# A change to a kernel

A Trainium2 kernel in Tile. Each change is traced through the code before it is run; then its result is given, and at the end why.

## The inputs

From the reference program:

~~~python
D_MODEL = 2048
BATCH = 1
SEQ = 256
DEPTH = 1
A_HEADS = 8
A_HEAD_DIM = 128
A_WIDTH = A_HEADS * A_HEAD_DIM
MOBA_BLOCK = 256
MOBA_TOPK = 3
MOBA_Q_CHUNK = 16
ROPE_THETA = 500000.0
ROPE_DIM = A_HEAD_DIM // 4
R_HEADS = 8
R_KEY_DIM = 128
R_VAL_DIM = 128
R_KWIDTH = R_HEADS * R_KEY_DIM
R_VWIDTH = R_HEADS * R_VAL_DIM
R_CHUNK = 64
N_BRANCH = 2
D_FF = 4 * D_MODEL
D_IN = 3 * A_WIDTH + 2 * R_KWIDTH + 2 * R_VWIDTH + N_BRANCH * D_MODEL
EPS = 1e-6
kernel_name = "hybrid_moba_hgrn2_gated_merge_block"
_drawn_inputs = setup_inputs
def setup_inputs(seed: int = 0) -> dict:
    key = jax.random.key(seed)
    ks = jax.random.split(key, 16)
    f32 = jnp.float32
    def nrm(k, shape, fan_in):
        return jax.random.normal(k, shape, f32) * (fan_in ** -0.5)
    def gain(k, shape):
        return 1.0 + 0.02 * jax.random.normal(k, shape, f32)
    return {
        "x": jax.random.normal(ks[0], (BATCH, SEQ, D_MODEL), f32),
        "w_in": nrm(ks[1], (DEPTH, D_MODEL, D_IN), D_MODEL),
        "b_gate": 0.02 * jax.random.normal(ks[2], (DEPTH, N_BRANCH, D_MODEL), f32),
        "attn_norm_g": gain(ks[3], (DEPTH, D_MODEL)),
        "q_norm_g": gain(ks[4], (DEPTH, A_HEAD_DIM)),
        "k_norm_g": gain(ks[5], (DEPTH, A_HEAD_DIM)),
        "hgrn_lb_logits": 0.5 * jax.random.normal(ks[6], (DEPTH + 1, R_KWIDTH), f32),
        "hgrn_out_norm_g": gain(ks[7], (DEPTH, R_VAL_DIM)),
        "w_up_a": nrm(ks[8], (DEPTH, A_WIDTH, D_MODEL), A_WIDTH),
        "w_up_r": nrm(ks[9], (DEPTH, R_VWIDTH, D_MODEL), R_VWIDTH),
        "w_out": nrm(ks[10], (DEPTH, D_MODEL, D_MODEL), D_MODEL),
        "mlp_norm_g": gain(ks[11], (DEPTH, D_MODEL)),
        "w_mlp1": nrm(ks[12], (DEPTH, D_MODEL, D_FF), D_MODEL),
        "w_mlp2": nrm(ks[13], (DEPTH, D_FF, D_MODEL), D_FF),
    }
def setup_inputs(seed=0):
    import zlib
    import numpy as np
    out = dict(_drawn_inputs(seed))
    spreads = {}
    factors = {'b_gate': 8.0,
     'attn_norm_g': 7.369,
     'q_norm_g': 8.0,
     'k_norm_g': 8.0,
     'hgrn_lb_logits': 2.976,
     'hgrn_out_norm_g': 31.956,
     'mlp_norm_g': 9.127}
    for name, (base, spread) in spreads.items():
        noise = np.random.default_rng([zlib.crc32(name.encode()), seed]).standard_normal(out[name].shape)
        drawn = base * np.exp(spread * noise) if base else spread * noise
        out[name] = jnp.asarray(drawn.astype(out[name].dtype))
    for name, factor in factors.items():
        out[name] = (out[name] * factor).astype(out[name].dtype)
    return out
~~~

## The kernel

This version passes the check below.

~~~python
from contextlib import ExitStack
import numpy as np
import concourse.bass as bass
import concourse.tile as tile
from concourse import mybir
from concourse._compat import with_exitstack
F32 = mybir.dt.float32
F32R = mybir.dt.float32r
I32 = mybir.dt.int32
AF = mybir.ActivationFunctionType
OP = mybir.AluOpType
AX = mybir.AxisListType
P = 128
T = 256
D = 2048
KD = D // P
NH = 8
FF = 8192
EPS = 1e-6
NEG = -1e30
UW = 2048
LEVELS = 8
WARM = 8
@with_exitstack
def layer_kernel(ctx: ExitStack, tc: tile.TileContext, xT, vecs, wv, wm, wg, wu, wo, w1, w2, cf, cm, out):
    nc = tc.nc
    cp = ctx.enter_context(tc.tile_pool(name="const", bufs=1))
    wp = ctx.enter_context(tc.tile_pool(name="weights", bufs=3))
    dp = ctx.enter_context(tc.tile_pool(name="spill", bufs=1, space=bass.MemoryType.DRAM))
    catp = ctx.enter_context(tc.tile_pool(name="cat", bufs=1))
    early = ExitStack()
    pool = {
        "g": early.enter_context(tc.tile_pool(name="gen", bufs=20)),
        "s": early.enter_context(tc.tile_pool(name="small", bufs=3)),
        "m": early.enter_context(tc.tile_pool(name="pmain", bufs=4, space=bass.MemoryType.PSUM)),
        "p": early.enter_context(tc.tile_pool(name="pside", bufs=4, space=bass.MemoryType.PSUM)),
    }
    cnt = [0]
    def uid(s):
        cnt[0] += 1
        return f"{s}_{cnt[0]}"
    def g4(s, shape=(P, 1024), dt=F32):
        return pool["g"].tile(list(shape), dt, tag="g", name=uid(s))
    def s1(s, dt=F32, n=256):
        return pool["s"].tile([P, n], dt, tag=f"s{n}", name=uid(s), bufs=6 if n == 256 else 3)
    def bank(s, where="p"):
        return pool[where].tile([P, 512], F32, tag="b", name=uid(s))
    units = []
    for u in range(16):
        units.append(wv[u])
    for u in range(40):
        units.append(wm[u])
    for u in range(16):
        units.append(wg[u])
    for u in range(16):
        units += [wm[40 + u], wu[u]]
    for u in range(16):
        units.append(wo[u])
    MLP = len(units)
    def rows(k, b):
        half, s, q = k // 8, k // 4 % 2, k % 4
        at = 32 * half + 8 * b
        w = w2[at : at + 8].rearrange("(u s) p f -> s p u f", s=2)[s]
        return w[:, :, q * 512 : (q + 1) * 512]
    split = {}
    raws = {}
    def pieces(u):
        n = 4 if u < 2 else 2 if u < 6 else 1
        w = UW // n
        return [slice(i * w, (i + 1) * w) for i in range(n)]
    def load(u):
        if u >= len(units) or u in raws:
            return
        raws[u] = wp.tile([P, UW], F32, tag="raw", name=f"raw{u}")
        for s in pieces(u):
            if u < 4:
                load_x(u, s)
            nc.sync.dma_start(raws[u][:, s], units[u][:, s])
    xr = []
    def load_x(c, s):
        if s.start == 0:
            xr.append(g4("xr", (P, 4, T)))
        if s.start % 1024 == 0:
            k = slice(s.start // 512, s.start // 512 + 2)
            nc.sync.dma_start(xr[c][:, k, :], xT[c][:, k, :])
    def two_parts(u):
        return [wp.tile([P, UW], F32R, tag=n, name=f"{n}{u}") for n in ("hi", "lo")]
    def cut(u):
        if u >= len(units):
            return
        raw = raws.pop(u)
        hi, lo = two_parts(u)
        for s in pieces(u):
            if u < 4:
                parts_of_x(range(4 * u + s.start // 512, 4 * u + s.stop // 512))
            nc.scalar.activation(hi[:, s], raw[:, s], AF.Copy)
            nc.vector.tensor_sub(lo[:, s], raw[:, s], hi[:, s].bitcast(F32))
        split[u] = (hi, lo)
    AHEAD = 2
    done = [0]
    later = []
    def ahead(u):
        if u < MLP:
            load(u)
            cut(u)
        elif u - MLP < len(later):
            split[u] = later[u - MLP][0]()
    def unit():
        u = done[0]
        done[0] += 1
        ahead(u + AHEAD)
        return split.pop(u)
    side = []
    budget = [0.0]
    def step(allow=2.8):
        budget[0] = min(allow, budget[0] + allow)
        for s in list(side[:2]):
            if budget[0] <= 0:
                break
            c = next(s, None)
            if c is None:
                side.remove(s)
            else:
                budget[0] -= c
    def drain():
        while side:
            for s in list(side):
                if next(s, None) is None:
                    side.remove(s)
    NV = 16 + 16 + 32 + 3 + 16
    vt = cp.tile([P, NV], F32, name="vt")
    nc.scalar.dma_start(vt, vecs)
    warm = pool["g"].tile([P, 512], F32R, tag="g", name="warm")
    nc.vector.memset(warm.bitcast(F32), 0.0)
    pwarm = bank("pwarm")
    for i in range(WARM):
        nc.tensor.matmul(pwarm, warm[:, :P], warm, start=True, stop=True)
    first = cp.tile([P, 1], F32, name="first")
    nc.scalar.activation(first, warm[:, :1].bitcast(F32), AF.Copy)
    for u in range(3):
        load(u)
    ident = cp.tile([P, P], F32, name="ident")
    ahead_consts = pool["s"].tile([P, 768], F32, name="consts", bufs=1)
    cmask = ahead_consts[:, :256]
    rope = ahead_consts[:32, 256:768]
    eye32 = cp.tile([P, 32], I32, name="eye32")
    left = cp.tile([P, 5, 16], I32, name="left")
    def load_consts():
        nc.sync.dma_start(ident, cf[:, :128])
        nc.sync.dma_start(cmask, cf[:, 128:384])
        nc.sync.dma_start(rope, cf[:32, 384:896])
        for b in range(4):
            r = slice(32 * b, 32 * b + 32)
            nc.sync.dma_start(eye32[r], cm[r, 32 * b : 32 * b + 32])
            m = cm[r, 128:].rearrange("p (v c) -> p v c", v=5)
            nc.sync.dma_start(left[r], m[:, :, 16 * b : 16 * b + 16])
    g_in = vt[:, 0:16]
    g_mlp = vt[:, 16:32]
    b_gate = vt[:, 32:64].rearrange("p (a k) -> p a k", a=2)
    g_q, g_k, g_o = (vt[:, 64 + i : 65 + i] for i in range(3))
    lbl = vt[:, 67:83].rearrange("p (a h) -> p a h", a=2)
    ones_r = cp.tile([P, P], F32R, name="ones_r")
    nc.vector.memset(ones_r.bitcast(F32), 1.0)
    ones = cp.tile([P, P], F32, name="ones")
    nc.vector.memset(ones, 1.0)
    eps_t = cp.tile([P, 1], F32, name="eps_t")
    nc.vector.memset(eps_t, EPS)
    lsc_t = cp.tile([P, 1], F32, name="lsc_t")
    nc.vector.memset(lsc_t, float(-0.5 * np.log(128.0)))
    xcat = catp.tile([P, KD, 512], F32R, tag="cat", name="xcat")
    def parts_of_x(ks):
        for k in ks:
            src = xr[k // 4][:, k % 4, :]
            nc.scalar.activation(xcat[:, k, :T], src, AF.Copy, scale=g_in[:, k : k + 1])
            nc.vector.scalar_tensor_tensor(
                xcat[:, k, T:], src, g_in[:, k : k + 1], xcat[:, k, :T].bitcast(F32), op0=OP.mult, op1=OP.subtract
            )
    for u in range(2):
        cut(u)
    def rms_rows(ps, dst, n):
        nc.scalar.activation(dst, ps, AF.Sqrt, scale=1.0 / n, bias=eps_t)
        nc.vector.reciprocal(dst, dst)
    rstd = cp.tile([P, T], F32, name="rstd")
    rcol = cp.tile([P, 2], F32, name="rcol")
    lb = cp.tile([P, 2, NH], F32, name="lb")
    def prepare():
        acc = g4("acc", (P, 4, T))
        for c in range(4):
            if c == 0:
                nc.scalar.activation(acc, xr[0], AF.Square)
            else:
                sq = g4("xsq", (P, 4, T))
                nc.scalar.activation(sq, xr[c], AF.Square)
                nc.vector.tensor_add(acc, acc, sq)
            if c % 2:
                yield 1.2 * c
        ssum = s1("ssum")
        nc.vector.tensor_reduce(ssum, acc.rearrange("p k t -> p t k"), axis=AX.X, op=OP.add)
        yield 1.2
        ps = bank("ps_ss")
        for t in range(2):
            nc.tensor.matmul(ps[:, t : t + 1], ssum[:, t * P : (t + 1) * P], ones[:, :1], start=True, stop=True)
        rms_rows(ps[:, :2], rcol, D)
        ps = bank("ps_ss")
        nc.tensor.matmul(ps[:, :T], ones, ssum, start=True, stop=True)
        rms_rows(ps[:, :T], rstd, D)
        yield 2.2
        lbm = cp.tile([P, NH], F32, name="lbm")
        lbe = cp.tile([P, 2, NH], F32, name="lbe")
        nc.vector.tensor_max(lbm, lbl[:, 0, :], lbl[:, 1, :])
        for i in range(2):
            nc.vector.tensor_sub(lbe[:, i, :], lbl[:, i, :], lbm)
        nc.scalar.activation(lbe, lbe, AF.Exp)
        nc.vector.tensor_add(lbm, lbe[:, 0, :], lbe[:, 1, :])
        nc.vector.reciprocal(lbm, lbm)
        nc.vector.tensor_mul(lb[:, 0, :], lbe[:, 0, :], lbm)
        nc.vector.tensor_scalar(lb[:, 1, :], lb[:, 0, :], -1.0, 1.0, op0=OP.mult, op1=OP.add)
        yield 1.0
    vv, ii = [[g4(n, (P, 1024)) for _ in range(2)] for n in ("v", "i")]
    def leave(c, pst):
        for t in range(2):
            dst = (vv if c < 2 else ii)[t][:, (c % 2) * 512 : (c % 2 + 1) * 512]
            nc.scalar.activation(dst, pst[t], AF.Copy, scale=rcol[:, t : t + 1])
    full = []
    for c in range(4):
        pst = [bank(f"pv{t}", "m") for t in range(2)]
        for q in range(4):
            hi, lo = unit()
            hi, lo = (x.rearrange("p (k f) -> p k f", k=4) for x in (hi, lo))
            for k in range(4):
                kk = 4 * q + k
                for t in range(2):
                    xh = xcat[:, kk, t * P : (t + 1) * P]
                    xl = xcat[:, kk, T + t * P : T + (t + 1) * P]
                    nc.tensor.matmul(pst[t], xh, hi[:, k, :], start=(kk == 0), stop=False)
                    nc.tensor.matmul(pst[t], xh, lo[:, k, :], start=False, stop=False)
                    nc.tensor.matmul(pst[t], xl, hi[:, k, :], start=False, stop=(kk == KD - 1))
            if c == 0 and q == 3:
                load_consts()
                side.append(prepare())
            step(3.6)
            if q == 3 and full:
                leave(*full.pop())
        full.append((c, pst))
    leave(*full.pop())
    def ws(parts, pst=None):
        pst = pst if pst is not None else bank("pw", "m")
        n = len(parts)
        for i, (h, l, cat) in enumerate(parts):
            nc.tensor.matmul(pst, h, cat, start=(i == 0), stop=False)
        for i, (h, l, cat) in enumerate(parts):
            nc.tensor.matmul(pst[:, T:], l, cat[:, :T], start=False, stop=(i == n - 1))
        return pst
    def unit_parts(hi, lo, cats, off=0):
        return [
            (hi[:, off + k * P : off + (k + 1) * P], lo[:, off + k * P : off + (k + 1) * P], c)
            for k, c in enumerate(cats)
        ]
    def summed(pst, dst):
        c = s1("cross")
        nc.scalar.activation(c, pst[:, T:], AF.Copy)
        nc.vector.tensor_add(dst, pst[:, :T], c)
    xcats = [xcat[:, k, :] for k in range(KD)]
    def project(dst):
        pst = ws(unit_parts(*unit(), xcats))
        s = s1("s")
        summed(pst, s)
        nc.vector.tensor_mul(dst, s, rstd)
    def to_parts(dst, src, lo_engine=None):
        nc.scalar.activation(dst[0], src, AF.Copy)
        nc.vector.tensor_sub(dst[1], src, dst[0].bitcast(F32))
    orc = [None] * NH
    oac = [None] * NH
    ro = [None] * 2
    def recur(g, q, f):
        sg = g4("rsg", (P, 4, T))
        nc.scalar.activation(sg, q, AF.Sigmoid)
        nc.scalar.activation(f, f, AF.Sigmoid)
        nc.vector.tensor_mul(q, q, sg)
        yield 1.2
        for h in range(4):
            hh = 4 * g + h
            nc.vector.tensor_scalar(
                f[:, h, :], f[:, h, :], lb[:, 1, hh : hh + 1], lb[:, 0, hh : hh + 1], op0=OP.mult, op1=OP.add
            )
        ks = g4("rks", (P, 4, T))
        nc.vector.tensor_scalar(ks, f, -1.0, 1.0, op0=OP.mult, op1=OP.add)
        sd = g4("rsd", (P, 8, P))
        nc.gpsimd.memset(sd, 0.0)
        near = s1("near").rearrange("p (i t) -> p i t", i=8)
        nc.gpsimd.memset(near, 0.0)
        yield 1.5
        pd = bank("pd")
        for h in range(4):
            for t in range(2):
                for b in range(4):
                    c = slice(t * P + 32 * b, t * P + 32 * b + 32)
                    i = 2 * h + t
                    nc.tensor.matmul(
                        pd[32 * b : 32 * b + 32, i * 32 : (i + 1) * 32], ks[:, h, c], q[:, h, c], start=True, stop=True
                    )
        nc.vector.copy_predicated(
            near,
            eye32[:, None, :].to_broadcast([P, 8, 32]),
            pd[:, :256].rearrange("p (i t) -> p i t", i=8),
        )
        qp = g4("rqp", (P, 4, T))
        nc.vector.tensor_mul(qp, q, f)
        yield 2.3
        sx = g4("rsx", (P, 4, P))
        tot = f.rearrange("p h t -> p (h t)")
        for lv in range(LEVELS):
            h2 = 1 << lv
            nb = P // (2 * h2)
            pd = bank("pd")
            if lv < 7:
                for h in range(4):
                    for t in range(2):
                        i = 2 * h + t
                        if lv < 5:
                            for b in range(4):
                                c = slice(t * P + 32 * b, t * P + 32 * b + 32)
                                rhs = qp[:, h, c].rearrange("p (n a j) -> p n a j", a=2, j=h2)[:, :, 1, :]
                                dst = pd[32 * b : 32 * b + 32, i * 16 : (i + 1) * 16]
                                nc.tensor.matmul(
                                    dst.rearrange("p (n j) -> p n j", j=h2), ks[:, h, c], rhs, start=True, stop=True
                                )
                            continue
                        for n in range(nb):
                            at = n * 2 * h2
                            c = t * P + at
                            nc.tensor.matmul(
                                pd[at : at + h2, i * h2 : (i + 1) * h2],
                                ks[:, h, c : c + h2], qp[:, h, c + h2 : c + 2 * h2], start=True, stop=True,
                            )
                if lv < 5:
                    mk = left[:, lv, :].rearrange("p (n j) -> p n j", j=h2)
                    dst = near.rearrange("p i (n a j) -> p i n a j", a=2, j=h2)[:, :, :, 1, :]
                    nc.vector.copy_predicated(
                        dst,
                        mk[:, None, :, :].to_broadcast([P, 8, 16 // h2, h2]),
                        pd[:, :128].rearrange("p (i n j) -> p i n j", i=8, j=h2),
                    )
                    if lv == 4:
                        for b in range(4):
                            r = slice(32 * b, 32 * b + 32)
                            nc.scalar.activation(sd[r, :, r], near[r], AF.Copy)
                else:
                    for n in range(nb):
                        at = n * 2 * h2
                        nc.scalar.activation(
                            sd[at : at + h2, :, at + h2 : at + 2 * h2],
                            pd[at : at + h2, : 8 * h2].rearrange("p (i j) -> p i j", i=8), AF.Copy,
                        )
                kv = ks.rearrange("p h (n a j) -> p (h n) a j", a=2, j=h2)
                qv = qp.rearrange("p h (n a j) -> p (h n) a j", a=2, j=h2)
                tv = tot.rearrange("p (n a) -> p n a", a=2)
                n = kv.shape[1]
                nc.vector.tensor_mul(kv[:, :, 0, :], kv[:, :, 0, :], tv[:, :, 1:2].to_broadcast([P, n, h2]))
                nc.vector.tensor_mul(qv[:, :, 1, :], qv[:, :, 1, :], tv[:, :, 0:1].to_broadcast([P, n, h2]))
                nt = pool["s"].tile([P, n], F32, tag="tot" if n > 256 else "tots", name=uid("tot"), bufs=2)
                nc.vector.tensor_mul(nt, tv[:, :, 0], tv[:, :, 1])
                tot = nt
                yield 2.2
            else:
                for h in range(4):
                    nc.tensor.matmul(
                        pd[:, h * P : (h + 1) * P], ks[:, h, :P], qp[:, h, P:], start=True, stop=True
                    )
                nc.scalar.activation(sx, pd.rearrange("p (h t) -> p h t", h=4), AF.Copy)
                yield 0.1
        o = g4("ro", (P, 4, T))
        for b in range(2):
            po = bank("po")
            for j in range(2):
                h = 2 * b + j
                hc = slice((4 * g + h) * P, (4 * g + h + 1) * P)
                nc.tensor.matmul(po[:, j * T : j * T + P], ii[0][:, hc], sd[:, 2 * h, :], start=True, stop=True)
                nc.tensor.matmul(po[:, j * T + P : (j + 1) * T], ii[0][:, hc], sx[:, h, :], start=True, stop=False)
                nc.tensor.matmul(
                    po[:, j * T + P : (j + 1) * T], ii[1][:, hc], sd[:, 2 * h + 1, :], start=False, stop=True
                )
            nc.scalar.activation(o[:, 2 * b : 2 * b + 2, :], po.rearrange("p (h t) -> p h t", h=2), AF.Copy)
        ro[g] = o
        yield 0.1
    def head_rms(x, log_scale=0.0):
        sq = g4("sq", (P, 4, T))
        nc.scalar.activation(sq, x, AF.Square)
        yield 0.1
        sh = g4("sqh", (P, 4, T), F32R)
        nc.scalar.activation(sh, sq, AF.Copy)
        sl = g4("sql", (P, 4, T), F32R)
        nc.vector.tensor_sub(sl, sq, sh.bitcast(F32))
        yield 1.2
        for b in range(2):
            pb = bank("pb")
            hs = slice(2 * b, 2 * b + 2)
            nc.tensor.matmul(pb, ones_r, sh[:, hs, :], start=True, stop=False)
            nc.tensor.matmul(pb, ones_r, sl[:, hs, :], start=False, stop=True)
            nc.scalar.activation(
                sq[:, hs, :], pb.rearrange("p (h t) -> p h t", h=2), AF.Ln, scale=1.0 / P, bias=eps_t
            )
        nc.scalar.activation(sq, sq, AF.Exp, scale=-0.5, bias=log_scale)
        yield 0.1
        return sq
    def recur_out(g, sg):
        o = ro[g]
        rs = yield from head_rms(o)
        nc.vector.scalar_tensor_tensor(o, o, g_o, rs, op0=OP.mult, op1=OP.mult)
        nc.vector.tensor_mul(o, o, sg)
        yield 2.3
        for b in range(2):
            oc = g4("orc", (P, 2, 512), F32R)
            to_parts((oc[:, :, :T], oc[:, :, T:]), o[:, 2 * b : 2 * b + 2, :])
            for j in range(2):
                orc[4 * g + 2 * b + j] = oc[:, j, :]
        yield 1.2
    shuf = [(i + 16) % 32 for i in range(32)]
    def rotate(x):
        r = pool["g"].tile([32, 4, T], F32, tag="g", name=uid("rot"))
        nc.vector.stream_shuffle(r, x[:32], shuf)
        nc.vector.tensor_mul(x[:32], x[:32], rope[:, None, :T].to_broadcast([32, 4, T]))
        yield 2.3
        nc.vector.tensor_mul(r, r, rope[:, None, T:].to_broadcast([32, 4, T]))
        nc.vector.tensor_add(x[:32], x[:32], r)
        yield 2.3
    def attend(g, q, k):
        rq = yield from head_rms(q, lsc_t)
        nc.vector.scalar_tensor_tensor(q, q, g_q, rq, op0=OP.mult, op1=OP.mult)
        yield 1.2
        yield from rotate(q)
        rk = yield from head_rms(k)
        nc.vector.scalar_tensor_tensor(k, k, g_k, rk, op0=OP.mult, op1=OP.mult)
        yield 1.2
        yield from rotate(k)
        nmx = pool["s"].tile([P, 8], F32, tag="c8", name=uid("nmx"), bufs=8)
        sm = pool["s"].tile([P, 8], F32, tag="c8", name=uid("sm"), bufs=8)
        pt = []
        l0 = g4("l0", (P, 4, P))
        l1 = g4("l1", (P, 4, T))
        for t, l in ((0, l0), (1, l1)):
            w = (t + 1) * P
            mk = cmask[:, T - w :]
            per = 512 // w
            for b in range(4 // per):
                pl = bank("pl")
                for j in range(per):
                    h = b * per + j
                    nc.tensor.matmul(
                        pl[:, j * w : (j + 1) * w], q[:, h, t * P : (t + 1) * P], k[:, h, :w], start=True, stop=True
                    )
                nc.vector.tensor_add(
                    l[:, b * per : (b + 1) * per, :],
                    pl.rearrange("p (h s) -> p h s", h=per),
                    mk[:, None, :].to_broadcast([P, per, w]),
                )
            c = slice(4 * t, 4 * t + 4)
            nc.vector.tensor_reduce(nmx[:, c], l, axis=AX.X, op=OP.max, negate=True)
            for h in range(4):
                i = 4 * t + h
                nc.scalar.activation(
                    l[:, h, :], l[:, h, :], AF.Exp, bias=nmx[:, i : i + 1], accum_out=sm[:, i : i + 1]
                )
            yield 1.5 * (t + 1)
            nc.vector.reciprocal(sm[:, c], sm[:, c])
            nc.vector.tensor_mul(l, l, sm[:, c][:, :, None].to_broadcast([P, 4, w]))
            yield 0.6 * (t + 1) + 0.2
            for s in range(t + 1):
                ptr = bank("ptr")
                for h in range(4):
                    nc.tensor.transpose(ptr[:, h * P : (h + 1) * P], l[:, h, s * P : (s + 1) * P], ident)
                d = g4("pt", (P, 4, P))
                nc.scalar.activation(d, ptr.rearrange("p (h t) -> p h t", h=4), AF.Copy)
                pt.append(d)
            yield 0.1
        for b in range(2):
            po = bank("po")
            for j in range(2):
                h = 2 * b + j
                hc = slice((4 * g + h) * P, (4 * g + h + 1) * P)
                nc.tensor.matmul(po[:, j * T : j * T + P], vv[0][:, hc], pt[0][:, h, :], start=True, stop=True)
                nc.tensor.matmul(po[:, j * T + P : (j + 1) * T], vv[0][:, hc], pt[1][:, h, :], start=True, stop=False)
                nc.tensor.matmul(po[:, j * T + P : (j + 1) * T], vv[1][:, hc], pt[2][:, h, :], start=False, stop=True)
            oc = g4("oac", (P, 2, 512), F32R)
            to_parts((oc[:, :, :T], oc[:, :, T:]), po.rearrange("p (h t) -> p h t", h=2))
            for j in range(2):
                oac[4 * g + 2 * b + j] = oc[:, j, :]
        yield 1.2
    for g in range(2):
        q = g4("rq", (P, 4, T))
        f = g4("rf", (P, 4, T))
        for d in (q, f):
            for h in range(4):
                project(d[:, h, :])
                step()
        side.append(recur(g, q, f))
    for g in range(2):
        sg = g4("sgr", (P, 4, T))
        for h in range(4):
            project(sg[:, h, :])
            step()
        nc.scalar.activation(sg, sg, AF.Sigmoid)
        side.append(recur_out(g, sg))
    for g in range(2):
        q = g4("aq", (P, 4, T))
        k = g4("ak", (P, 4, T))
        for d in (q, k):
            for h in range(4):
                project(d[:, h, :])
                step()
        side.append(attend(g, q, k))
    ga = []
    for j in range(KD):
        if j % 4 == 0:
            gt = g4("ga", (P, 4, T))
        project(gt[:, j % 4, :])
        ga.append(gt[:, j % 4, :])
        step()
    drain()
    mcat = []
    for j in range(KD):
        gr = s1("gr")
        project(gr)
        sig = nc.scalar.activation(gr, gr, AF.Sigmoid, bias=b_gate[:, 1, j : j + 1])
        with tc.issue_after(sig.ins):
            nc.scalar.activation(ga[j], ga[j], AF.Sigmoid, bias=b_gate[:, 0, j : j + 1])
        hi, lo = unit()
        pr = ws(unit_parts(hi, lo, orc, 1024))
        pa = ws(unit_parts(hi, lo, oac, 0))
        r = s1("r")
        summed(pr, r)
        nc.vector.tensor_mul(r, r, gr)
        a = s1("a")
        summed(pa, a)
        nc.vector.tensor_mul(a, a, ga[j])
        nc.vector.tensor_add(a, a, r)
        if j % 2 == 0:
            mt = g4("mcat", (P, 2, 512), F32R)
        to_parts((mt[:, j % 2, :T], mt[:, j % 2, T:]), a)
        mcat.append(mt[:, j % 2, :])
    x2cats = []
    EIGHTHS = 8
    LAST = EIGHTHS - 1
    ucat = {}
    usum = {}
    upart = {}
    pairs = {}
    sums = [[dp.tile([P, 512], F32, name=f"sum{h}{i}") for i in range(7)] for h in range(2)]
    def raw_of(name, src):
        if name[0] == "w":
            r = wp.tile([P, UW], F32, tag="raw", name=uid(name))
        else:
            r = pool["s"].tile([P, UW], F32, tag="raw2", name=uid(name), bufs=2)
        if len(src.shape) == 2:
            nc.sync.dma_start(r, src)
        else:
            nc.sync.dma_start(r.rearrange("p (u f) -> p u f", u=4), src)
        return r
    def halves(r):
        hi, lo = two_parts(uid("w"))
        nc.scalar.activation(hi, r, AF.Copy)
        nc.vector.tensor_sub(lo, r, hi.bitcast(F32))
        return hi, lo
    def s2(s):
        return pool["s"].tile([P, 2, T], F32, tag="s512", name=uid(s), bufs=4)
    def norm2():
        ps2 = bank("ps_ss2", "p")
        for t in range(2):
            nc.tensor.matmul(ps2[:, t : t + 1], acc2[:, t * P : (t + 1) * P], ones[:, :1], start=True, stop=True)
        nc.vector.tensor_scalar(rcol2, ps2[:, :2], 1.0 / D, EPS, op0=OP.mult, op1=OP.add)
        nc.vector.reciprocal(rcol2, rcol2)
    def first(c, j):
        def prep():
            return halves(raw_of("w1", w1[8 * c + j]))
        def run():
            if j == 0:
                ucat[c] = []
                usum[c] = [g4("uk", (P, 4, T)) for _ in range(2)]
            if j % 2 == 0:
                pairs[c] = pool["m"].tile([P, 2, 512], F32, tag="pair", name=uid("pu"), bufs=2)
            both = pairs[c]
            ws(unit_parts(*unit(), x2cats), both[:, j % 2, :])
            if c == 0 and j == 0:
                norm2()
            if j % 2 == 0:
                return
            cross = s2("cross")
            nc.scalar.activation(cross, both[:, :, T:], AF.Copy)
            t = s2("t")
            nc.vector.tensor_add(t, both[:, :, :T], cross)
            nc.scalar.activation(t, t, AF.Relu)
            u2 = usum[c][j // 4][:, j % 4 - 1 : j % 4 + 1, :]
            nc.scalar.activation(u2, t, AF.Square)
            ut = g4("ucat", (P, 2, 512), F32R)
            ucat[c].append(ut)
            to_parts((ut[:, :, :T], ut[:, :, T:]), u2)
            if j == 7 and c < LAST:
                side_sums(c)
        return prep, run
    def side_sums(c):
        (a1, a2), H = usum.pop(c), slice(0, P)
        L = slice(P, T)
        nc.vector.tensor_add(a2[:, :, L], a1[:, :, L], a2[:, :, L])
        nc.vector.tensor_sub(a1[:, :, L], a1[:, :, H], a1[:, :, L])
        nc.vector.tensor_sub(a1[:, :, H], a2[:, :, L], a1[:, :, H])
        nc.vector.tensor_sub(a2[:, :, H], a2[:, :, H], a1[:, :, H])
        parts = []
        for a in (a2, a1):
            h, l = (g4(n, (P, 4, T), F32R) for n in ("sh", "sl"))
            to_parts((h, l), a)
            parts.append((h, l))
        upart[c] = parts[::-1]
    def of_u(c, half, t):
        r = []
        for k in range(4 * half, 4 * half + 4):
            x = ucat[c][k // 2][:, k % 2, :]
            r.append((x[:, t * P : (t + 1) * P], x[:, T + t * P : T + (t + 1) * P]))
        return r
    def of_sum(c, half, t):
        h, l = upart[c][half]
        return [(h[:, k, t * P : (t + 1) * P], l[:, k, t * P : (t + 1) * P]) for k in range(4)]
    def rows_product(pst, stat, parts, begin, end):
        hi, lo = (w.rearrange("p (u k f) -> p k u f", u=4, k=4) for w in parts)
        for k, (xh, xl) in enumerate(stat):
            nc.tensor.matmul(pst, xh, hi[:, k], start=(begin and k == 0), stop=False)
            nc.tensor.matmul(pst, xh, lo[:, k], start=False, stop=False)
            nc.tensor.matmul(pst, xl, hi[:, k], start=False, stop=(end and k == 3))
    def seven(c, h):
        w = {}
        b1, b2 = 2 * h, 2 * h + 1
        def p_b11():
            w["b11"] = raw_of("b11", rows(2 * c, b1))
            return halves(w["b11"])
        def p_t1():
            w["b12"] = raw_of("b12", rows(2 * c, b2))
            nc.vector.tensor_sub(w["b11"], w["b12"], w["b11"])
            return halves(w["b11"])
        def p_t3():
            w["b22"] = raw_of("w22", rows(2 * c + 1, b2))
            nc.vector.tensor_sub(w["b12"], w["b22"], w["b12"])
            return halves(w["b12"])
        def p_b22():
            return halves(w["b22"])
        def p_t2():
            nc.vector.tensor_sub(w["b11"], w["b22"], w["b11"])
            return halves(w["b11"])
        def p_b21():
            w["b21"] = raw_of("b21", rows(2 * c + 1, b1))
            return halves(w["b21"])
        def p_t4():
            nc.vector.tensor_sub(w["b11"], w["b11"], w["b21"])
            return halves(w["b11"])
        def product(i, stat):
            def run():
                pst = bank(f"ps{i}", "p")
                rows_product(pst, stat(), unit(), True, True)
                r = pool["s"].tile([P, 512], F32, tag="stage", name=uid("stage"), bufs=4)
                nc.scalar.activation(r, pst, AF.Copy)
                if c == 0:
                    nc.gpsimd.dma_start(sums[h][i - 1], r)
                else:
                    nc.gpsimd.dma_start(sums[h][i - 1], r, accum_op=OP.add)
            return run
        return [
            (p_b11, product(1, lambda: of_u(c, 0, 0))),
            (p_t1, product(5, lambda: of_sum(c, 1, 1))),
            (p_t3, product(7, lambda: of_sum(c, 0, 1))),
            (p_b22, product(3, lambda: of_sum(c, 1, 0))),
            (p_t2, product(6, lambda: of_sum(c, 0, 0))),
            (p_b21, product(2, lambda: of_u(c, 1, 0))),
            (p_t4, product(4, lambda: of_u(c, 1, 1))),
        ]
    blocks = [[None] * 4 for _ in range(2)]
    back = []
    totals = {}
    def fetch():
        for h in range(2):
            tiles = [g4("back") for _ in range(4)]
            totals[h] = [t[:, i : i + 512] for t in tiles for i in (0, 512)][:7]
            for i in range(7):
                nc.gpsimd.dma_start(totals[h][i], sums[h][i])
        for i in range(4):
            t = g4("x2", (P, 4, T))
            nc.gpsimd.dma_start(t, kept[i])
            back.append(t)
    def combine(h):
        r1, r2, r3, r4, r5, r6, r7 = totals[h]
        nc.vector.tensor_add(r6, r1, r6)
        nc.vector.tensor_add(r1, r1, r2)
        nc.vector.tensor_add(r3, r3, r5)
        nc.vector.tensor_add(r3, r3, r6)
        nc.vector.tensor_add(r7, r7, r6)
        nc.vector.tensor_sub(r4, r7, r4)
        nc.vector.tensor_add(r5, r7, r5)
        for t, (x, y) in enumerate(((r1, r3), (r4, r5))):
            blocks[t][2 * h], blocks[t][2 * h + 1] = x, y
    def turn(b):
        for j in range(4):
            ptr = bank("pt", "p")
            for t in range(2):
                nc.tensor.transpose(ptr[:, t * P : (t + 1) * P], blocks[t][b][:, j * P : (j + 1) * P], ident)
            d = back[b][:, j, :]
            nc.vector.tensor_add(d, ptr[:, :T], d)
            (nc.scalar if j % 2 else nc.sync).dma_start(out[4 * b + j], d)
    ends = {}
    def closing(b, h):
        def prep():
            return halves(raw_of("w2", rows(2 * LAST + h, b)))
        def run():
            if h == 0:
                if b % 2 == 0:
                    two = pool["m"].tile([P, 2, 512], F32, tag="pair", name=uid("pz"), bufs=2)
                    ends[b] = [two[:, t, :] for t in range(2)]
                else:
                    ends[b] = [bank(f"pz{t}", "p") for t in range(2)]
            parts = unit()
            for t in range(2):
                rows_product(ends[b][t], of_u(LAST, h, t), parts, h == 0, h == 1)
            if b == 0 and h == 0:
                fetch()
            if h == 1:
                if b % 2 == 0:
                    combine(b // 2)
                for t in range(2):
                    d = blocks[t][b]
                    nc.vector.tensor_add(d, ends[b][t], d)
                    nc.scalar.activation(d, d, AF.Copy, scale=rcol2[:, t : t + 1])
            elif b > 0:
                turn(b - 1)
        return prep, run
    work = [first(0, j) for j in range(8)]
    for c in range(LAST):
        f = [first(c + 1, j) for j in range(8)]
        s7 = seven(c, 0) + seven(c, 1)
        for name in "fssfssfssfssfssfsfsfss":
            work.append((f if name == "f" else s7).pop(0))
    work += [closing(b, h) for b in range(4) for h in range(2)]
    later.extend(work)
    x2 = []
    for c in range(4):
        t = g4("x2", (P, 4, T))
        nc.gpsimd.dma_start(t, xT[c])
        x2.append(t)
    x2cat = catp.tile([P, KD, 512], F32R, tag="cat", name="x2cat")
    acc2 = cp.tile([P, T], F32, name="acc2")
    for j in range(KD):
        pst = ws(unit_parts(*unit(), mcat))
        d = x2[j // 4][:, j % 4, :]
        nc.vector.tensor_add(d, pst[:, :T], d)
        nc.vector.tensor_add(d, pst[:, T:], d)
        nc.scalar.activation(x2cat[:, j, :T], d, AF.Copy, scale=g_mlp[:, j : j + 1])
        nc.vector.scalar_tensor_tensor(
            x2cat[:, j, T:], d, g_mlp[:, j : j + 1], x2cat[:, j, :T].bitcast(F32), op0=OP.mult, op1=OP.subtract
        )
        if j == 0:
            nc.scalar.activation(acc2, d, AF.Square)
        else:
            sq = s1("sq2")
            nc.scalar.activation(sq, d, AF.Square)
            nc.vector.tensor_add(acc2, acc2, sq)
    rcol2 = cp.tile([P, 2], F32, name="rcol2")
    kept = dp.tile([4, P, 4, T], F32, name="kept")
    x2cats.extend(x2cat[:, k, :] for k in range(KD))
    for c in range(4):
        nc.gpsimd.dma_start(kept[c], x2[c])
    early.close()
    pool["g"] = ctx.enter_context(tc.tile_pool(name="gen2", bufs=16))
    pool["s"] = ctx.enter_context(tc.tile_pool(name="small2", bufs=3))
    pool["m"] = ctx.enter_context(tc.tile_pool(name="ppair", bufs=2, space=bass.MemoryType.PSUM))
    pool["p"] = ctx.enter_context(tc.tile_pool(name="pone", bufs=4, space=bass.MemoryType.PSUM))
    for _, run in work:
        run()
    turn(3)
def _consts():
    pos = np.arange(T, dtype=np.float32)
    inv = np.float32(500000.0) ** (-np.arange(0, 32, 2, dtype=np.float32) / np.float32(32))
    ang = (pos[:, None] * inv[None, :].astype(np.float32)).astype(np.float32)
    cos, sin = np.cos(ang).astype(np.float32).T, np.sin(ang).astype(np.float32).T
    cf = np.zeros((P, 896), np.float32)
    cf[:, :128] = np.eye(P, dtype=np.float32)
    i = np.arange(P)
    cf[:, 256:384] = np.where(i[None, :] <= i[:, None], 0.0, NEG)
    cf[:32, 384:640] = np.concatenate([cos, cos])
    cf[:32, 640:896] = np.concatenate([-sin, sin])
    cm = np.zeros((P, 128 + 5 * 64), np.int32)
    cm[:, :128] = np.eye(P)
    for lv in range(5):
        h = 1 << lv
        for c in range(64):
            b = (c // h) * 2 * h
            cm[b : b + h, 128 + 64 * lv + c] = 1
    return cf, cm
def _ws(w):
    k, f = w.shape
    return np.ascontiguousarray(w.reshape(k // P, P, f // P, P).transpose(2, 1, 0, 3))
def kernel(**inputs):
    import concourse.bacc as bacc
    from concourse.bass_utils import run_bass_kernel_spmd
    a = {n: np.asarray(v) for n, v in inputs.items()}
    w_in = a["w_in"][0]
    cols = {}
    at = 0
    for n, w in zip(("qa", "ka", "va", "qr", "fr", "ir", "gr", "ga", "gb"), [1024] * 7 + [2048] * 2):
        cols[n] = w_in[:, at : at + w]
        at += w
    wv = np.concatenate([cols["va"], cols["ir"]], axis=1)
    wv = wv.reshape(4, 4, P, 4, 512).transpose(3, 0, 2, 1, 4).reshape(16, P, UW)
    tiles = {n: _ws(cols[n]).reshape(-1, P, UW) for n in ("qa", "ka", "qr", "fr", "gr", "ga", "gb")}
    wm = np.concatenate(
        [tiles[n][4 * g : 4 * g + 4] for g in range(2) for n in ("qr", "fr")]
        + [tiles["gr"]]
        + [tiles[n][4 * g : 4 * g + 4] for g in range(2) for n in ("qa", "ka")]
        + [tiles["gb"]]
    )
    wu = np.stack([_ws(a["w_up_a"][0]), _ws(a["w_up_r"][0])], axis=2).reshape(16, P, UW)
    wo = _ws(a["w_out"][0]).reshape(16, P, UW)
    w1 = _ws(a["w_mlp1"][0]).reshape(64, P, UW)
    w2 = _ws(a["w_mlp2"][0]).reshape(16, P, 4, UW)
    w2 = np.ascontiguousarray(w2.reshape(16, P, 2, 2, UW).transpose(2, 0, 3, 1, 4)).reshape(64, P, UW)
    vecs = np.concatenate(
        [
            a["attn_norm_g"].reshape(16, P).T,
            a["mlp_norm_g"].reshape(16, P).T,
            a["b_gate"].reshape(32, P).T,
            a["q_norm_g"].reshape(P, 1),
            a["k_norm_g"].reshape(P, 1),
            a["hgrn_out_norm_g"].reshape(P, 1),
            a["hgrn_lb_logits"].reshape(16, P).T,
        ],
        axis=1,
    )
    xT = a["x"][0].T.reshape(4, 4, P, T).transpose(0, 2, 1, 3)
    cf, cm = _consts()
    arrays = {
        "xT": xT, "vecs": vecs, "wv": wv, "wm": wm, "wg": tiles["ga"], "wu": wu, "wo": wo,
        "w1": w1, "w2": w2, "cf": cf, "cm": cm,
    }
    arrays = {n: np.ascontiguousarray(v) for n, v in arrays.items()}
    nc = bacc.Bacc("TRN2", target_bir_lowering=False, num_devices=1)
    args = [
        nc.dram_tensor(n, v.shape, mybir.dt.from_np(v.dtype), kind="ExternalInput").ap() for n, v in arrays.items()
    ]
    out = nc.dram_tensor("out", (16, P, T), F32, kind="ExternalOutput").ap()
    with tile.TileContext(nc) as tc:
        layer_kernel(tc, *args, out)
    r = run_bass_kernel_spmd(nc, [arrays], core_ids=[0])
    got = np.asarray(r.results[0]["out"])
    return np.ascontiguousarray(got.reshape(D, T).T)[None]
~~~

## The check

Each version is built for the chip and then run in the instruction-level simulator with its race detector on. The run must end, and the outputs must be finite and agree with the reference within bounds. A version can fail by a data race, a semaphore race, a deadlock, NaN or inf, wrong values, a read of memory that it has not written, or a refusal by the build. The simulator fills memory that was never written with NaN and refuses most reads of bytes that still belong to an earlier tile. Tile gives a tile its slot at its first write; tiles of one tag take their slots in the order in which the code first writes them, while other ready work may be reordered; a deadlock over slots is found when the kernel is built. The race detector takes semaphore waits and drains, with what follows from them, as order. Queue order serves between TensorE's matmuls and transposes, except in the row-tile case below; on another engine it does not order a compute instruction's write after an earlier compute instruction's read, whatever the distance. It also counts as data races, when nothing orders them, two engines on one PSUM bank and 32-partition quadrant, reads included; two matmuls from different row tiles of one tiling mode into one bank and quadrant; and two Pool instructions in which different Q7 cores both read or both write the same 16 partitions, the cores being counted from each operand's start partition. A wait on an engine's compute instruction covers its earlier compute instructions. Most reads of SBUF or PSUM bytes last written under another tensor's name are refused, padding included.

## Change 1, to the kernel above

~~~diff
--- before.py
+++ after.py
@@ -32,9 +32,9 @@
     pool = {
         "g": early.enter_context(tc.tile_pool(name="gen", bufs=20)),
         "s": early.enter_context(tc.tile_pool(name="small", bufs=3)),
-        "m": early.enter_context(tc.tile_pool(name="pmain", bufs=4, space=bass.MemoryType.PSUM)),
-        "p": early.enter_context(tc.tile_pool(name="pside", bufs=4, space=bass.MemoryType.PSUM)),
     }
+    pm = ctx.enter_context(tc.tile_pool(name="pmain", bufs=2, space=bass.MemoryType.PSUM))
+    pp = ctx.enter_context(tc.tile_pool(name="pside", bufs=4, space=bass.MemoryType.PSUM))
     cnt = [0]
     def uid(s):
         cnt[0] += 1
@@ -43,8 +43,16 @@
         return pool["g"].tile(list(shape), dt, tag="g", name=uid(s))
     def s1(s, dt=F32, n=256):
         return pool["s"].tile([P, n], dt, tag=f"s{n}", name=uid(s), bufs=6 if n == 256 else 3)
-    def bank(s, where="p"):
-        return pool[where].tile([P, 512], F32, tag="b", name=uid(s))
+    def bank(s):
+        return pp.tile([P, 512], F32, tag="b", name=uid(s))
+    def two_banks(s):
+        return pm.tile([P, 2, 512], F32, tag="pair", name=uid(s))
+    half = []
+    def main_bank(s):
+        if not half:
+            two = two_banks(s)
+            half.extend((two[:, 1, :], two[:, 0, :]))
+        return half.pop()
     units = []
     for u in range(16):
         units.append(wv[u])
@@ -99,16 +107,21 @@
     AHEAD = 2
     done = [0]
     later = []
-    def ahead(u):
-        if u < MLP:
-            load(u)
-            cut(u)
-        elif u - MLP < len(later):
-            split[u] = later[u - MLP][0]()
+    def stage_of(m, name):
+        if 0 <= m < len(later) and name in later[m]:
+            return later[m][name]()
     def unit():
         u = done[0]
         done[0] += 1
-        ahead(u + AHEAD)
+        m = u - MLP
+        stage_of(m + 3, "add")
+        if u + AHEAD < MLP:
+            load(u + AHEAD)
+            cut(u + AHEAD)
+        else:
+            split[u + AHEAD] = stage_of(m + 2, "split")
+        stage_of(m + 5, "load5")
+        stage_of(m + 4, "load")
         return split.pop(u)
     side = []
     budget = [0.0]
@@ -223,7 +236,7 @@
             nc.scalar.activation(dst, pst[t], AF.Copy, scale=rcol[:, t : t + 1])
     full = []
     for c in range(4):
-        pst = [bank(f"pv{t}", "m") for t in range(2)]
+        pst = [main_bank("pv") for t in range(2)]
         for q in range(4):
             hi, lo = unit()
             hi, lo = (x.rearrange("p (k f) -> p k f", k=4) for x in (hi, lo))
@@ -244,7 +257,7 @@
         full.append((c, pst))
     leave(*full.pop())
     def ws(parts, pst=None):
-        pst = pst if pst is not None else bank("pw", "m")
+        pst = pst if pst is not None else main_bank("pw")
         n = len(parts)
         for i, (h, l, cat) in enumerate(parts):
             nc.tensor.matmul(pst, h, cat, start=(i == 0), stop=False)
@@ -545,7 +558,7 @@
     usum = {}
     upart = {}
     pairs = {}
-    sums = [[dp.tile([P, 512], F32, name=f"sum{h}{i}") for i in range(7)] for h in range(2)]
+    sums = [dp.tile([P, 7, 512], F32, name=f"sum{h}") for h in range(2)]
     def raw_of(name, src):
         if name[0] == "w":
             r = wp.tile([P, UW], F32, tag="raw", name=uid(name))
@@ -564,26 +577,28 @@
     def s2(s):
         return pool["s"].tile([P, 2, T], F32, tag="s512", name=uid(s), bufs=4)
     def norm2():
-        ps2 = bank("ps_ss2", "p")
+        ps2 = bank("ps_ss2")
         for t in range(2):
             nc.tensor.matmul(ps2[:, t : t + 1], acc2[:, t * P : (t + 1) * P], ones[:, :1], start=True, stop=True)
         nc.vector.tensor_scalar(rcol2, ps2[:, :2], 1.0 / D, EPS, op0=OP.mult, op1=OP.add)
         nc.vector.reciprocal(rcol2, rcol2)
     def first(c, j):
-        def prep():
-            return halves(raw_of("w1", w1[8 * c + j]))
+        w = {}
+        def load():
+            w["w"] = raw_of("w1", w1[8 * c + j])
         def run():
             if j == 0:
                 ucat[c] = []
                 usum[c] = [g4("uk", (P, 4, T)) for _ in range(2)]
             if j % 2 == 0:
-                pairs[c] = pool["m"].tile([P, 2, 512], F32, tag="pair", name=uid("pu"), bufs=2)
-            both = pairs[c]
-            ws(unit_parts(*unit(), x2cats), both[:, j % 2, :])
+                pairs[c, j // 2] = two_banks("pu")
+            ws(unit_parts(*unit(), x2cats), pairs[c, j // 2][:, j % 2, :])
+        def post():
             if c == 0 and j == 0:
                 norm2()
             if j % 2 == 0:
                 return
+            both = pairs[c, j // 2]
             cross = s2("cross")
             nc.scalar.activation(cross, both[:, :, T:], AF.Copy)
             t = s2("t")
@@ -596,7 +611,7 @@
             to_parts((ut[:, :, :T], ut[:, :, T:]), u2)
             if j == 7 and c < LAST:
                 side_sums(c)
-        return prep, run
+        return {"load": load, "split": lambda: halves(w["w"]), "run": run, "post": post}
     def side_sums(c):
         (a1, a2), H = usum.pop(c), slice(0, P)
         L = slice(P, T)
@@ -628,60 +643,50 @@
     def seven(c, h):
         w = {}
         b1, b2 = 2 * h, 2 * h + 1
-        def p_b11():
-            w["b11"] = raw_of("b11", rows(2 * c, b1))
-            return halves(w["b11"])
-        def p_t1():
-            w["b12"] = raw_of("b12", rows(2 * c, b2))
-            nc.vector.tensor_sub(w["b11"], w["b12"], w["b11"])
-            return halves(w["b11"])
-        def p_t3():
-            w["b22"] = raw_of("w22", rows(2 * c + 1, b2))
-            nc.vector.tensor_sub(w["b12"], w["b22"], w["b12"])
-            return halves(w["b12"])
-        def p_b22():
-            return halves(w["b22"])
-        def p_t2():
-            nc.vector.tensor_sub(w["b11"], w["b22"], w["b11"])
-            return halves(w["b11"])
-        def p_b21():
-            w["b21"] = raw_of("b21", rows(2 * c + 1, b1))
-            return halves(w["b21"])
-        def p_t4():
-            nc.vector.tensor_sub(w["b11"], w["b11"], w["b21"])
-            return halves(w["b11"])
-        def product(i, stat):
+        def l(name, half, b):
+            def load():
+                w[name] = raw_of(name, rows(2 * c + half, b))
+            return load
+        def less(dst, x, y):
+            def add():
+                nc.vector.tensor_sub(w[dst], w[x], w[y])
+            return add
+        def product(i, stat, of, **stages):
+            at = {}
             def run():
-                pst = bank(f"ps{i}", "p")
-                rows_product(pst, stat(), unit(), True, True)
+                at["p"] = bank(f"ps{i}")
+                rows_product(at["p"], stat(), unit(), True, True)
+            def post():
                 r = pool["s"].tile([P, 512], F32, tag="stage", name=uid("stage"), bufs=4)
-                nc.scalar.activation(r, pst, AF.Copy)
+                nc.scalar.activation(r, at["p"], AF.Copy)
                 if c == 0:
-                    nc.gpsimd.dma_start(sums[h][i - 1], r)
+                    nc.gpsimd.dma_start(sums[h][:, i - 1, :], r)
                 else:
-                    nc.gpsimd.dma_start(sums[h][i - 1], r, accum_op=OP.add)
-            return run
+                    nc.gpsimd.dma_start(sums[h][:, i - 1, :], r, accum_op=OP.add)
+            return {"split": lambda: halves(w[of]), "run": run, "post": post, **stages}
         return [
-            (p_b11, product(1, lambda: of_u(c, 0, 0))),
-            (p_t1, product(5, lambda: of_sum(c, 1, 1))),
-            (p_t3, product(7, lambda: of_sum(c, 0, 1))),
-            (p_b22, product(3, lambda: of_sum(c, 1, 0))),
-            (p_t2, product(6, lambda: of_sum(c, 0, 0))),
-            (p_b21, product(2, lambda: of_u(c, 1, 0))),
-            (p_t4, product(4, lambda: of_u(c, 1, 1))),
+            product(1, lambda: of_u(c, 0, 0), "b11", load=l("b11", 0, b1)),
+            product(3, lambda: of_sum(c, 1, 0), "w22", load=l("w22", 1, b2)),
+            product(5, lambda: of_sum(c, 1, 1), "b11", load5=l("b12", 0, b2), add=less("b11", "b12", "b11")),
+            product(7, lambda: of_sum(c, 0, 1), "b12", add=less("b12", "w22", "b12")),
+            product(6, lambda: of_sum(c, 0, 0), "w22", add=less("w22", "w22", "b11")),
+            product(2, lambda: of_u(c, 1, 0), "b21", load=l("b21", 1, b1)),
+            product(4, lambda: of_u(c, 1, 1), "b21", add=less("b21", "w22", "b21")),
         ]
     blocks = [[None] * 4 for _ in range(2)]
     back = []
     totals = {}
     def fetch():
         for h in range(2):
-            tiles = [g4("back") for _ in range(4)]
-            totals[h] = [t[:, i : i + 512] for t in tiles for i in (0, 512)][:7]
-            for i in range(7):
-                nc.gpsimd.dma_start(totals[h][i], sums[h][i])
+            totals[h] = []
+            for i in range(0, 7, 2):
+                n = min(2, 7 - i)
+                t = g4("back")
+                nc.gpsimd.dma_start(t[:, : n * 512].rearrange("p (i f) -> p i f", i=n), sums[h][:, i : i + n, :])
+                totals[h] += [t[:, k * 512 : (k + 1) * 512] for k in range(n)]
         for i in range(4):
             t = g4("x2", (P, 4, T))
-            nc.gpsimd.dma_start(t, kept[i])
+            nc.sync.dma_start(t, kept[i])
             back.append(t)
     def combine(h):
         r1, r2, r3, r4, r5, r6, r7 = totals[h]
@@ -696,7 +701,7 @@
             blocks[t][2 * h], blocks[t][2 * h + 1] = x, y
     def turn(b):
         for j in range(4):
-            ptr = bank("pt", "p")
+            ptr = bank("pt")
             for t in range(2):
                 nc.tensor.transpose(ptr[:, t * P : (t + 1) * P], blocks[t][b][:, j * P : (j + 1) * P], ident)
             d = back[b][:, j, :]
@@ -704,18 +709,22 @@
             (nc.scalar if j % 2 else nc.sync).dma_start(out[4 * b + j], d)
     ends = {}
     def closing(b, h):
-        def prep():
-            return halves(raw_of("w2", rows(2 * LAST + h, b)))
+        w = {}
+        def load():
+            w["w"] = raw_of("w2", rows(2 * LAST + h, b))
         def run():
             if h == 0:
                 if b % 2 == 0:
-                    two = pool["m"].tile([P, 2, 512], F32, tag="pair", name=uid("pz"), bufs=2)
+                    two = two_banks("pz")
                     ends[b] = [two[:, t, :] for t in range(2)]
                 else:
-                    ends[b] = [bank(f"pz{t}", "p") for t in range(2)]
+                    ends[b] = [bank(f"pz{t}") for t in range(2)]
             parts = unit()
             for t in range(2):
                 rows_product(ends[b][t], of_u(LAST, h, t), parts, h == 0, h == 1)
+            if (b, h) in turns:
+                turn(turns[b, h])
+        def post():
             if b == 0 and h == 0:
                 fetch()
             if h == 1:
@@ -725,14 +734,13 @@
                     d = blocks[t][b]
                     nc.vector.tensor_add(d, ends[b][t], d)
                     nc.scalar.activation(d, d, AF.Copy, scale=rcol2[:, t : t + 1])
-            elif b > 0:
-                turn(b - 1)
-        return prep, run
+        return {"load": load, "split": lambda: halves(w["w"]), "run": run, "post": post}
+    turns = {(2, 0): 0, (2, 1): 1, (3, 1): 2}
     work = [first(0, j) for j in range(8)]
     for c in range(LAST):
         f = [first(c + 1, j) for j in range(8)]
         s7 = seven(c, 0) + seven(c, 1)
-        for name in "fssfssfssfssfssfsfsfss":
+        for name in "fssfssfssfs" * 2:
             work.append((f if name == "f" else s7).pop(0))
     work += [closing(b, h) for b in range(4) for h in range(2)]
     later.extend(work)
@@ -766,10 +774,13 @@
     early.close()
     pool["g"] = ctx.enter_context(tc.tile_pool(name="gen2", bufs=16))
     pool["s"] = ctx.enter_context(tc.tile_pool(name="small2", bufs=3))
-    pool["m"] = ctx.enter_context(tc.tile_pool(name="ppair", bufs=2, space=bass.MemoryType.PSUM))
-    pool["p"] = ctx.enter_context(tc.tile_pool(name="pone", bufs=4, space=bass.MemoryType.PSUM))
-    for _, run in work:
-        run()
+    post = None
+    for item in work:
+        item["run"]()
+        if post:
+            post()
+        post = item["post"]
+    post()
     turn(3)
 def _consts():
     pos = np.arange(T, dtype=np.float32)
~~~

### Trace

**Step 1. Hunks in order.**
- Pools: PSUM pools `pm` (2 slots) and `pp` (4 slots) go on `ctx`; `early` keeps `gen` and `small`.
- `bank` always uses `pp`. `two_banks` gives `[P, 2, 512]` from `pm`, tag "pair". `main_bank` hands out its halves through the list `half`.
- `ahead` becomes `stage_of` inside `unit`: add(m+3), load/cut or split(m+2), load5(m+5), load(m+4).
- The c loop and `ws` take `main_bank`.
- `sums` becomes one DRAM tile `[P, 7, 512]` per h.
- `first` becomes load/split/run/post; `pairs` is keyed by (c, j//2).
- `seven` gets a new product order 1,3,5,7,6,2,4 and new in-place weight sums.
- `fetch` moves two sums per DMA; `kept` returns on `nc.sync`.
- `closing` and `turns`: the turns move later.
- Work string `"fssfssfssfs" * 2`.
- The final loop runs item n+1 before the post of item n.

**Step 2. PSUM space and operands.** A pair tile is 2 × 512 × 4 = 4096 bytes, two banks; two slots make four banks. `pp` adds four, so eight of eight. A half, `two[:, 0, :]`, lies in one bank, so each 512-wide matmul stays in one bank as the Trainium skill's PSUM page requires. `early.close()` now closes `small` and `gen` while the later-opened `pm` and `pp` stay open. Within SBUF the order is still last in, first out, and PSUM is another space. How the builder treats such nesting is not printed.

**Step 3. Can the shared halves deadlock?** In the c loop each c takes one tile. c=2 reuses c=0's slot, and `leave(*full.pop())` for c=0 was written at q==3 of c=1. c=3's tile leaves before any `project`. Halves then taken: 16 + 8 + 16 + 16 by projections, 48 in the mcat loop, 16 in the x2 loop. All are even, so `half` ends empty and nothing half-used stays behind.
In mcat the tiles are (gr0, pr0), (pa0, gr1), (pr1, pa1). The third needs the first back; its readers `summed(pr, r)` and `project(gr)` stand before it in the code. No cycle.

**Step 4. Is every unit loaded before it is split?** `later.extend(work)` stands before the x2 loop, where m runs from -16 to -1. Item 0 is loaded at m=-4 and split at m=-2. At m=-2, `u + AHEAD < MLP` is false, so the split branch begins exactly at item 0. At the tail `stage_of` returns None, stored under keys never popped. Items 0 to 7 are all "w1", which use `wp`; the first `pool["s"]` load is item 9 at m=5, after `small2` exists.

**Step 5. The weight sums by hand.** For c=0, h=0 the items are f8, s9(1), s10(3), f11, s12(5), s13(7), f14, s15(6), s16(2), f17, s18(4).
- b11 is loaded at m=5, split at 7. w22 is loaded at 6, split at 8. b12 comes through load5 at 7.
- m=9: add(12) makes b11 = b12 - b11, after split(9) read the raw b11. Split(12) is at m=10.
- m=10: add(13) makes b12 = w22 - b12, after add(12) used b12 and split(10) used w22. Split at 11.
- m=12: add(15) makes w22 = w22 - T1. Split at 13.
- b21 is loaded at 12, split at 14; m=15: add(18) makes b21 = T2 - b21, split at 16.

The old code formed T1 = b12 - b11, T3 = b22 - b12, T2 = b22 - T1, T4 = T2 - b21. These match, and each product keeps its stationary operand and its number, so `combine` still receives r1 to r7 rightly.

**Step 6. Raw slots.** raw2 has two slots. b21, loaded at the end of m=12, needs one of them back; b12's last reader is split(13), at m=11, and b11's is add(15), first in unit 12. The next b11 (item 20, load at 16) takes the one that b21 left, last read by m=12. The next b12 (load5 at 18) takes b21's, last read by split(18) at 16. The next b21 (item 27, load at 23) follows add(26), first in unit 23.
Tag raw has three slots, and w22 lives from m=6 to 15. Raw items near it are 8, 11, 14, 17, loaded at 4, 7, 10, 13 and split at 6, 9, 12, 15, so at most two raw tiles live beside one more free. Even if 17 waited on w22, add(18) is written before split(17). hi and lo are live for m, m+1, m+2: three slots. This holds.

**Step 7. Deferred posts: does a run read what its post has not made?** Item 8's run precedes post(7), which ends `ucat[0]` and runs `side_sums(0)`. Item 9 and item 10 come after it, so `of_u(0,…)` and `upart[0]` exist. In a later block the last f is item 28 and its post follows run(29); item 30 is the next f, item 31 the first reader. For c=7, closing(0,0) follows post(28). The pair of items 0 and 1 empties in post(1), after run(2) took the other slot; item 4 needs the first slot after that. At most two product banks are pending in `pp`.

**Step 8. gen2's 16 slots.** Midway: ucat 4 + 4, usum 2, upart 4 = 14. At post(28) new upart tiles follow run(26) and run(29), the last readers of the old upart and ucat. In `fetch`: 8 sum tiles + 4 x2 + `ucat[7]` 4 = 16, exactly full. Everything older has its last reader already written, so this is a wait and not a cycle.

**Step 9. DRAM.** Each `sums[h][:, i - 1, :]` is written at c=0, then accumulated. The DMA page warns that accumulates on the same bytes need a semaphore wait; these are tile accesses, whose dependencies are tracked, and slices differ per i. `fetch` runs in post(0,0), after run(0,1), and the last product's post came after run(0,0). Pieces 2,2,2,1 are sliced to n*512, so the unwritten half of the last tile is not read. `kept` moving to sync keeps its tracked dependency on the earlier writes.

**Step 10. Closing.** Post(0,1) combines and finishes block 0 after run(1,0); turn(0) is in run(2,0). Post(1,1) follows run(2,0); turn(1) is in run(2,1). Post(2,1) follows run(3,0); turn(2) is in run(3,1). turn(3) follows the last post. During turn(0), `ends[1]` holds two `pp` banks and four `pt` tiles share two; each is freed by its own `tensor_add`, so progress is possible.

**Step 11. Names.** `half` is local in `rows` and a parameter in `of_u` and `l`; the inner `load` does not hide the one `unit` calls; `turns` is set before any run.

**Step 12. Weighing.** No fault was found. The riskiest new access is the long-lived in-place w22 read by add(18), traced in steps 5 and 6. The remaining doubt is the pool nesting and the exactly full gen2. The forecast is a pass.

Verdict before the run: it passes the check (chance of passing: 87 in 100).

### Result

The version passed the check. It also gave the right result on a Trainium2 chip.

## Why change 1 passed

A near version read memory that it had not written, or went out of bounds:

~~~text
RuntimeError: Attempt to read data for psum tensor pu_482_6496 (id: 120) accessed memory that's potentially conflicting with
  - pw_469_6313 (line 49, id: 117)
~~~

From that version to this one:

~~~diff
--- before.py
+++ after.py
@@ -592,6 +592,6 @@
                 usum[c] = [g4("uk", (P, 4, T)) for _ in range(2)]
             if j % 2 == 0:
-                pairs[c] = two_banks("pu")
-            ws(unit_parts(*unit(), x2cats), pairs[c][:, j % 2, :])
+                pairs[c, j // 2] = two_banks("pu")
+            ws(unit_parts(*unit(), x2cats), pairs[c, j // 2][:, j % 2, :])
         def post():
             if c == 0 and j == 0:
@@ -599,5 +599,5 @@
             if j % 2 == 0:
                 return
-            both = pairs[c]
+            both = pairs[c, j // 2]
             cross = s2("cross")
             nc.scalar.activation(cross, both[:, :, T:], AF.Copy)
~~~

The main risk is the new loop: `item["run"]()` of the next item comes before `post()` of the previous one. Items 0 to 7 are all `first(0, j)`, so run(2) allocates the next pair tile before post(1) reads the old one.

The line that keeps this right is `pairs[c, j // 2] = two_banks("pu")`, with `both = pairs[c, j // 2]` in `post`: post(1) still finds the tile of items 0 and 1.

In the near version `pairs[c]` was overwritten by run(2). Post(1) then took the new tile, of which only half 0 had been written, and `both[:, :, T:]` read half 1 as well. Its message, a read of `pu_482_6496` conflicting with `pw_469_6313`, fits: half 1 still held bytes of an earlier `main_bank` tile in that slot. That `pu_482` is the tile from run(2) is likely, not printed.

By the order of `work`, only posts 1, 3 and 5 meet this. Post(7) runs after run(8), which writes under c = 1, and later "f" items always have an "s" between them.

The deciding rule, that most reads of bytes still belonging to an earlier tile are refused, comes from the check and the message. The other reuses hold as traced.

The trace in hindsight. Step 7 came closest: "The pair of items 0 and 1 empties in post(1), after run(2) took the other slot". It states the overlap but never names the key `(c, j // 2)` that makes it safe, which step 1 only lists. Step 12 named the w22 read as the riskiest instead, so the main risk was closed only in part.

Step 7 is false in "For c=7, closing(0,0) follows post(28)": item 28 is the last "f" of c = 1. For c = 7 it is 8 + 22 * 6 + 20 = 160, with closing(0,0) at 162; the order claimed still holds.

The recounts of the weight sums, the raw slots and the 16 gen2 tiles stand. The pass settles step 2's open doubt on closing `early` under later pools, and step 12's on the full gen2.

To carry over. When the reading half of an item is moved behind the next item's run, check that each value it looks up by key, such as `pairs[c]`, is not replaced by that next run, above all where items of one kind follow each other directly.
